# A change to a kernel

A Trainium2 kernel in raw Bass for eight cores. Each change is traced through the code before it is run; then its result is given, and at the end why.

## The inputs

From the reference program:

~~~python
D_MODEL = 1024
BATCH = 32
SEQ = 256
DEPTH = 1
DEC_BATCH = 8
DEC_SEQ = 1024
PAST_LEN = 256
GRID_W = 64
N_HEADS = 8
N_KV_HEADS = 2
HEAD_DIM = 64
GROUP = N_HEADS // N_KV_HEADS
ATTN_W = N_HEADS * HEAD_DIM
KV_W = N_KV_HEADS * HEAD_DIM
WINDOW = 128
ATTN_SCALE = HEAD_DIM ** -0.5
ROPE_BASE = 10000.0
ROPE_PAIRS_AXIS = HEAD_DIM // 4
D_RNN = 512
N_RNN_BLOCKS = 8
RNN_BLOCK = D_RNN // N_RNN_BLOCKS
CONV_W = 4
CONV_LEFT = 2
RG_C = 8.0
D_MIX = ATTN_W + D_RNN
D_IN = ATTN_W + 2 * KV_W + 2 * D_RNN
N_MOD = 6
PEER_HEADS = 8
N_KEYS = 128
N_EXPERTS = N_KEYS * N_KEYS
PEER_DQ = 256
PEER_TOPK = 16
PEER_BLOCK = 128
EPS = 1e-6
def setup_inputs(seed: int = 0) -> dict:
    key = jax.random.key(seed)
    ks = jax.random.split(key, 32)
    f32 = jnp.float32
    nrm = lambda k, shape, s: jax.random.normal(k, shape, f32) * s
    a0 = jax.random.uniform(ks[13], (DEPTH, 2, D_RNN), f32, 0.9, 0.999)
    sig = a0 ** (1.0 / RG_C)
    rg_lambda = jnp.log(sig) - jnp.log1p(-sig)
    return {
        "x_prompt": nrm(ks[0], (BATCH, SEQ, D_MODEL), 1.0),
        "x_sample": nrm(ks[1], (DEC_BATCH, DEC_SEQ, D_MODEL), 1.0),
        "cache_k": nrm(ks[2], (DEC_BATCH, DEPTH, PAST_LEN, N_KV_HEADS, HEAD_DIM), 1.0),
        "cache_v": nrm(ks[3], (DEC_BATCH, DEPTH, PAST_LEN, N_KV_HEADS, HEAD_DIM), 1.0),
        "state_rnn": nrm(ks[4], (DEC_BATCH, DEPTH, 2, D_RNN), 0.5),
        "c": nrm(ks[5], (DEC_BATCH, D_MODEL), 1.0),
        "c_ctx": nrm(ks[6], (D_MODEL,), 1.0),
        "w_mod": nrm(ks[7], (DEPTH, D_MODEL, N_MOD * D_MODEL), 0.5 * D_MODEL ** -0.5),
        "b_mod": nrm(ks[8], (DEPTH, N_MOD * D_MODEL), 0.02),
        "g_norm_mix": 1.0 + nrm(ks[9], (DEPTH, D_MODEL), 0.1),
        "g_norm_ffn": 1.0 + nrm(ks[10], (DEPTH, D_MODEL), 0.1),
        "w_in": nrm(ks[11], (DEPTH, D_MODEL, D_IN), D_MODEL ** -0.5),
        "conv_w": nrm(ks[12], (DEPTH, CONV_W, D_RNN), CONV_W ** -0.5),
        "conv_b": nrm(ks[14], (DEPTH, D_RNN), 0.02),
        "rg_w_a": nrm(ks[15], (DEPTH, 2, N_RNN_BLOCKS, RNN_BLOCK, RNN_BLOCK), RNN_BLOCK ** -0.5),
        "rg_b_a": nrm(ks[16], (DEPTH, 2, D_RNN), 0.02),
        "rg_w_i": nrm(ks[17], (DEPTH, 2, N_RNN_BLOCKS, RNN_BLOCK, RNN_BLOCK), RNN_BLOCK ** -0.5),
        "rg_b_i": nrm(ks[18], (DEPTH, 2, D_RNN), 0.02),
        "rg_lambda": rg_lambda,
        "attn_sink": nrm(ks[19], (DEPTH, N_HEADS), 0.5),
        "w_out": nrm(ks[20], (DEPTH, D_MIX, D_MODEL), D_MIX ** -0.5),
        "peer_w_query": nrm(ks[21], (DEPTH, D_MODEL, PEER_HEADS, PEER_DQ), D_MODEL ** -0.5),
        "peer_sub_keys": nrm(ks[22], (DEPTH, PEER_HEADS, 2, N_KEYS, PEER_DQ // 2), (PEER_DQ // 2) ** -0.5),
        "peer_u": nrm(ks[23], (DEPTH, N_EXPERTS, D_MODEL), D_MODEL ** -0.5),
        "peer_v": nrm(ks[24], (DEPTH, N_EXPERTS, D_MODEL), PEER_HEADS ** -0.5),
        "g_final": 1.0 + nrm(ks[25], (D_MODEL,), 0.1),
    }
~~~

## The kernel

This version passes the check below. Parts that the changes do not touch are left out, as marked.

~~~python
import numpy as np
from contextlib import ExitStack
import concourse.bass as bass
import concourse.mybir as mybir
from concourse.bass_utils import run_bass_kernel_spmd
F32 = mybir.dt.float32
BF16 = mybir.dt.bfloat16
I32 = mybir.dt.int32
U32 = mybir.dt.uint32
AF = mybir.ActivationFunctionType
ALU = mybir.AluOpType
AX = mybir.AxisListType
NCORES = 8
D = 1024
KC = 8
NT = 16
NTP = 8
SEQP = 256
SEQS = 1024
D_IN = 1792
ATTN_SCALE = 64 ** -0.5
EPS = 1e-6
NEXP = 16384
NG = 4
TPG = 4
TG = TPG * 128
NBLK = 128
GC = 8
NCH = NBLK // GC
LAG = 1
AT_NORM = lambda k: 2 + 6 * k
AT_QUERY = lambda c: 29 + 4 * c
AT_TOP = lambda k, step: (97, 114, 150, 186)[k] + (step if k == 0 else 2 * step)
AT_HOT = lambda k, b: (115, 151, 187, 223)[k] + (b * 36 // 16 if k < 3 else b * 19 // 16)
AT_FINAL = lambda k: 7 + 4 * k
LATE_CONV = 8
NXT = 3
LN_QUARTER = -2 * 0.6931471805599453
class Sems:
    def __init__(self, nc, es, at, final):
        self.nc, self.es, self.at, self.final = nc, es, at, final
        self.sem = {}
        self.count = {}
        self.passed = {}
    def _get(self, name):
        if name not in self.sem:
            self.sem[name] = self.es.enter_context(self.nc.semaphore("s_" + name))
            self.count[name] = 0
        return self.sem[name]
    def then_inc(self, inst, name, key=None, by=1):
        inst.then_inc(self._get(name), by)
        self.count[name] += by
        self.at[(name, key)] = self.count[name]
    def wait_ge(self, eng, name, key=None):
        value = self.at[(name, key)] if self.final else self.at.get((name, key), 1)
        if self.passed.get((eng.engine, name), 0) < value:
            eng.wait_ge(self._get(name), value)
            self.passed[(eng.engine, name)] = value
class Side:
    def __init__(self, gen):
        self.gen, self.at = gen, -1
    def run(self, blk):
        while self.gen is not None and self.at <= blk:
            self.at = next(self.gen, None)
            if self.at is None:
                self.gen = None
                self.at = 0
def build_nc():
    at = {}
    emit(at, False)
    return emit(at, True)
def emit(at, final):
    nc = bass.Bass("TRN2", target_bir_lowering=False)
    def din(name, shape, dt=F32):
        return nc.dram_tensor(name, list(shape), dt, kind="ExternalInput").ap()
    def dout(name, shape, dt=F32):
        return nc.dram_tensor(name, list(shape), dt, kind="ExternalOutput").ap()
# ... lines 78 to 109 left out
    uv16_d = nc.dram_tensor("uv16_scr", [NEXP, 2 * D], BF16, kind="Internal").ap()
    wq16_d = nc.dram_tensor("wq16_scr", [2048, D], BF16, kind="Internal").ap()
    gate_d = nc.dram_tensor("gate_scr", [NG, 16, 128, 128 * 32], BF16, kind="Internal").ap()
    mods_d = nc.dram_tensor("mods_scr", [2, 6144], F32, kind="Internal").ap()
    x1_d = nc.dram_tensor("x1_scr", [2048, D], F32, kind="Internal").ap()
    pe, act, dve, pool, sp = nc.tensor, nc.scalar, nc.vector, nc.gpsimd, nc.sync
    with ExitStack() as es:
        S = Sems(nc, es, at, final)
        def ps(stack, name, shape, dt=F32):
            return stack.enter_context(nc.psum_tensor("pp_" + name, list(shape), dt))
        def sb(stack, name, shape, dt=F32):
            return stack.enter_context(nc.sbuf_tensor("sb_" + name, list(shape), dt))
# ... lines 122 to 157 left out
            def load_wm(nb):
                if nb >= 4:
                    S.wait_ge(sp, "mods_mm", nb - 4)
                for hf in range(2):
                    S.then_inc(sp.dma_start(out=wm[nb % 4][:, hf * 4:(hf + 1) * 4, :],
                                      in_=wmod_v[:, hf * 4:(hf + 1) * 4, nb * 512:(nb + 1) * 512]),
                         f"wm{nb % 4}", nb, by=16)
# ... lines 165 to 175 left out
        def act_mods():
            S.wait_ge(act, "c_sink")
            S.then_inc(act.activation(out=esink[:], in_=sinkT[:], func=AF.Exp), "act_const", "esink")
            S.wait_ge(act, "c_fvec")
            S.then_inc(act.activation(out=rgtmp[:], in_=fvec[:, 36:44], func=AF.Exp, scale=-1.0), "act_const", "exp")
            S.wait_ge(act, "act_const", "exp")
            S.then_inc(act.activation(out=rgtmp[:], in_=rgtmp[:], func=AF.Ln, bias=1.0, scale=1.0), "act_const", "softplus")
            S.wait_ge(act, "c_cT")
            S.then_inc(act.activation(out=sgT[:], in_=cT[:], func=AF.Sigmoid), "act_const", "sgT")
        def dve_mods():
            S.wait_ge(dve, "act_const", "sgT")
            S.then_inc(dve.tensor_tensor(out=sT[:], in0=cT[:], in1=sgT[:], op=ALU.mult), "dve_const", "sT")
            S.wait_ge(dve, "c_bmod")
            for nb in range(12):
                S.wait_ge(dve, "mods_mm", nb)
                if nb >= 2:
                    S.wait_ge(dve, f"mods_out{nb % 2}", nb - 2)
                S.then_inc(dve.tensor_tensor(out=mrow[nb % 2][:], in0=psP[nb % 2][0:2, :],
                                       in1=bmod2[:, nb * 512:(nb + 1) * 512], op=ALU.add), "mods_row", nb)
        def pe_mods():
            S.wait_ge(pe, "dve_const", "sT")
            for nb in range(12):
                S.wait_ge(pe, f"wm{nb % 4}", nb)
                if nb >= 2:
                    S.wait_ge(pe, "mods_row", nb - 2)
                for kc in range(KC):
                    mm = pe.matmul(psP[nb % 2][0:2, :], lhsT=sT[:, 2 * kc:2 * kc + 2], rhs=wm[nb % 4][:, kc, :],
                                   start=(kc == 0), stop=(kc == KC - 1))
                S.then_inc(mm, "mods_mm", nb)
        def mods_over(eng):
            S.wait_ge(eng, "mods_out0", 10)
            S.wait_ge(eng, "mods_out1", 11)
        def sp_load_mods(which, stage, ga=True, pro=True):
            base = 0 if stage == "A" else 3 * D
            gsrc = gmix_d if stage == "A" else gffn_d
            def row(off):
                return mods_d[which:which + 1, base + off:base + off + D].to_broadcast([128, D])
            if ga:
                S.then_inc(sp.dma_start(out=GAb[:], in_=row(2 * D)), "m_ga", (stage, which), by=16)
            if pro:
                S.then_inc(sp.dma_start(out=SHb[:], in_=row(0)), "m_sh", (stage, which), by=16)
                S.then_inc(sp.dma_start(out=Gb[:], in_=row(D)), "m_g", (stage, which), by=16)
                S.then_inc(sp.dma_start(out=gtmp[:], in_=gsrc.to_broadcast([128, D])), "m_gt", (stage, which), by=16)
        def dve_load_mods(which, stage):
            S.wait_ge(dve, "m_g", (stage, which))
            S.wait_ge(dve, "m_gt", (stage, which))
            S.then_inc(dve.scalar_tensor_tensor(out=Gb[:], in0=Gb[:], scalar=1.0, in1=gtmp[:], op0=ALU.add, op1=ALU.mult),
                 "dve_mod", (stage, which))
# ... lines 224 to 231 left out
        PT = [sb(esA, f"PT{i}", [128, 5, 512], BF16) for i in range(2)]
# ... lines 233 to 292 left out
        CONV_AT = []
# ... lines 294 to 296 left out
        def convert(i):
            rows = slice(i // 2 * 1024, (i // 2 + 1) * 1024)
            src = (pu_d, pv_d)[i % 2]
            S.then_inc(pool.dma_start(out=uv16_d[rows, i % 2 * D:(i % 2 + 1) * D], in_=src[rows, :]), f"conv{i // 4}", by=16)
        def load_x(s, tl):
            r = s * 8 + tl
            if r >= NXT:
                S.wait_ge(sp, "xn", ((r - NXT) // 8, (r - NXT) % 8))
            src = xs_d if s else xp_d
            S.then_inc(sp.dma_start(out=xt[r % NXT][:], in_=src[tl * 128:(tl + 1) * 128, :]), f"xt{r % NXT}", r, by=16)
# ... lines 307 to 343 left out
        def residual_over(eng, s, tiles):
            for tl in tiles:
                S.wait_ge(eng, f"xo{tl}", ("out", s))
        def units(s):
            u = [("xr", nb, ch) for nb in range(2) for ch in range(4)]
            u += [("gy", nb, ch) for nb in range(2) for ch in range(4)]
            for nb in range(2):
                for p in range(5):
                    u += [("q", nb, p)] + ([("qs", nb, p)] if s else [])
            v = [("v", tl, 0) for tl in range(8)]
            if s == 0:
                for tl in range(8):
                    u.insert(10 + 3 * tl, v[tl])
                return u
            return u + v
        def wait_unit(eng, s, unit):
            what, i, j = unit
            if what == "v":
                S.wait_ge(eng, "kv", (s, i))
            elif what in ("q", "qs"):
                S.wait_ge(eng, "qk", (s, unit))
            else:
                S.wait_ge(eng, what, (s, i, j))
        def main_items(s):
            return [u for u in units(s) if u[0] not in ("xr", "qs")] + [("att", it, 0) for it in range(16)]
        AT_RG = lambda ch: 4 + 9 * ch
        def slots_of(s, b):
            if s == 0:
                return [(i, b // 2 * 2 + i, False) for i in range(2)]
            return [(i, b - 1 + i, False) for i in (0, 2, 1) if 0 <= b - 1 + i < 8] + [(3, 0, True), (4, 1, True)]
        def score_list(s):
            return [(it, sl) for it in range(16) for sl in slots_of(s, it // 2)]
        def pe_mixer():
            mods_over(pe)
            S.wait_ge(pe, "c_identb")
            for s in range(2):
                pe_front(s)
                pe_out(s)
        def pe_unit(s, x):
            what, i, j = units(s)[x]
            if x >= 2:
                wait_unit(pe, s, units(s)[x - 2])
            elif s == 1:
                S.wait_ge(pe, "o_mul", (0, 6, x))
            bank = psP[x % 2]
# ... lines 389 to 400 left out
        def pe_scores(s, it):
            b, kvh = it // 2, it % 2
            rows = slice(kvh * 64, kvh * 64 + 64)
            for sl in slots_of(s, b):
                n = score_list(s).index((it, sl))
                if n >= 3:
                    S.wait_ge(pe, "p_exp", (s, n - 3))
                place, kt, cached = sl
                keys = ckT if cached else kT
                S.then_inc(pe.matmul(psS_A[n % 3][:], lhsT=keys[rows, kt * 128:(kt + 1) * 128], rhs=qT[rows, :, b * 128:(b + 1) * 128],
                                     start=True, stop=True), "sc", (s, n))
# ... lines 412 to 425 left out
        def pe_turn(s, b):
            S.wait_ge(pe, "att_o", (s, 2 * b + 1))
            if b > 0:
                S.wait_ge(pe, "att_h", (s, b - 1))
            elif s == 1:
                S.wait_ge(pe, "rnn_t")
            for c in range(4):
                tp = pe.transpose(psTb[:, c * 128:(c + 1) * 128], ob[b % 2][:, c * 128:(c + 1) * 128], identb[:])
            S.then_inc(tp, "ot_tp", (s, b))
        def pe_front(s):
            def turn_in(tl):
                S.wait_ge(pe, "xn", (s, tl))
                if tl >= 2:
                    S.wait_ge(pe, "hm", (s, tl - 2))
                for kc in range(KC):
                    tp = pe.transpose(psSb[tl % 2][:, kc * 128:(kc + 1) * 128], xn[tl % 2][:, kc * 128:(kc + 1) * 128], identb[:])
                S.then_inc(tp, "tp", (s, tl))
# ... lines 443 to 482 left out
        def pe_rg(s):
            for ch in range(4):
                for k, (d, gate) in enumerate([(0, 0), (0, 1), (1, 0), (1, 1)]):
                    yield AT_RG(ch) + k - 1
                    S.wait_ge(pe, "xc", (s, ch))
                    for half in range(2):
                        if k > 0 or ch > 0:
                            S.wait_ge(pe, "rg_tanh", (s, ch, k - 1, half) if k > 0 else (s, ch - 1, 3, half))
                        elif s == 1:
                            S.wait_ge(pe, "o_mul", (0, 7, half))
                        S.then_inc(pe.matmul(psG[half][:], lhsT=rgw[:, (gate * 2 + d) * 4 + ch, :], rhs=xc[:, half * 512:(half + 1) * 512],
                                             start=True, stop=True), "rgp", (s, ch, k, half))
        def out_bank(tl, half):
            return (psP + psG)[(2 * tl + half) % 4]
# ... lines 497 to 513 left out
        def act_stats(xt, st, name, key):
            ss, rt, _ = st
            S.then_inc(act.activation(out=junk_act[:], in_=xt[:], func=AF.Square, accum_out=ss[:]), name + "_ss", key)
            S.wait_ge(act, name + "_ss", key)
            S.then_inc(act.activation(out=rt[:], in_=ss[:], func=AF.Sqrt, scale=1.0 / D, bias=EPS), name + "_rt", key)
        def act_mixer():
            mods_over(act)
            for s in range(2):
                act_front(s)
        def act_unit(s, x):
# ... lines 524 to 527 left out
            if what == "xr":
# ... lines 529 to 533 left out
                S.then_inc(act.activation(out=dst, in_=src, func=AF.Copy), "xr", (s, i, j))
            elif what == "gy":
                if s == 1:
                    residual_over(act, 0, (2, 3))
                S.then_inc(act.activation(out=gy[:, j, cols], in_=bank[:], func=AF.Gelu_apprx_tanh), "gy", (s, i, j))
            elif what == "q":
                S.then_inc(act.activation(out=kT[:, cols] if j == 4 else qT[:, j, cols], in_=bank[:], func=AF.Copy), "qk", (s, ("q", i, j)))
            elif what == "v":
                if s == 0 and i >= 4:
                    S.wait_ge(act, f"o_kv{i % 4}", ("v", i - 4))
# ... lines 544 to 548 left out
        def act_front(s):
            def stats(tl):
                r = s * 8 + tl
                S.wait_ge(act, f"xt{r % NXT}", r)
                if tl >= 2:
                    S.wait_ge(act, "st_rs", (s, tl - 2))
                act_stats(xt[r % NXT], st[tl % 2], "st", (s, tl))
            def hm_copy(tl):
                S.wait_ge(act, "tp", (s, tl))
                S.then_inc(act.activation(out=hm[:, :, tl * 128:(tl + 1) * 128],
                                          in_=psSb[tl % 2].rearrange("p (k t) -> p k t", k=KC), func=AF.Copy), "hm", (s, tl))
# ... lines 560 to 575 left out
            for t, item in enumerate(main_items(s)):
                what, i, j = item
                if what == "att":
# ... lines 579 to 585 left out
                    if i % 2 == 1 and i >= 3:
                        act_turned(s, (i - 3) // 2)
                elif not (s == 1 and what == "q"):
                    act_unit(s, units(s).index(item))
                rg.run(t)
            rg.run(1 << 30)
            act_turned(s, 7)
        def act_turned(s, b):
            S.wait_ge(act, "ot_tp", (s, b))
            S.then_inc(act.activation(out=hm[:, 0:4, b * 128:(b + 1) * 128],
                                      in_=psTb[:, 0:512].rearrange("p (c t) -> p c t", c=4), func=AF.Copy), "att_h", (s, b))
        def act_rg(s):
            S.wait_ge(act, "dve_const", "hb")
            for ch in range(4):
                for k, (d, gate) in enumerate([(0, 0), (0, 1), (1, 0), (1, 1)]):
# ... lines 601 to 603 left out
                    if ch > 0:
                        S.wait_ge(act, "rg_scan" if gate == 0 else "rg_out", (s, ch - 1, d) if gate == 0 else (s, ch - 1))
                    elif s == 1:
                        S.wait_ge(act, "o_add", (0, 7))
                        S.wait_ge(act, "rg_out", (0, 3))
# ... lines 609 to 623 left out
        def dve_mixer():
            mods_over(dve)
            S.wait_ge(dve, "act_const", "softplus")
            S.then_inc(dve.tensor_scalar(out=rgs[:, 0:8], in0=rgtmp[:], scalar1=-4.0, scalar2=None, op0=ALU.mult), "dve_const", "rgs4")
            S.then_inc(dve.tensor_scalar(out=rgs[:, 8:16], in0=rgtmp[:], scalar1=-8.0, scalar2=None, op0=ALU.mult), "dve_const", "rgs8")
            S.then_inc(dve.tensor_scalar(out=rgs[:, 16:24], in0=rgtmp[:], scalar1=-8.0, scalar2=LN_QUARTER, op0=ALU.mult, op1=ALU.add),
                       "dve_const", "rgsq")
            S.wait_ge(dve, "c_fvec")
            S.then_inc(dve.tensor_scalar(out=hb[:], in0=fvec[:, 20:36], scalar1=0.5, scalar2=None, op0=ALU.mult), "dve_const", "hb")
            for s in range(2):
                dve_front(s)
                dve_out(s)
        def dve_front(s):
# ... lines 637 to 643 left out
            for tl in range(8):
# ... lines 645 to 653 left out
                if tl >= 2:
                    S.wait_ge(dve, "tp", (s, tl - 2))
                elif s == 1:
                    S.wait_ge(dve, "tp", (0, 6 + tl))
                S.then_inc(dve.tensor_tensor(out=xn[tl % 2][:], in0=x[:], in1=SHb[:], op=ALU.add), "xn", (s, tl))
# ... lines 659 to 664 left out
            for t, item in enumerate(main_items(s)):
                what, i, j = item
                if what == "att":
# ... lines 668 to 671 left out
                    dve_att(s, i)
                elif s == 1 and what == "q":
                    x = units(s).index(item)
                    cols = slice(i * 512, (i + 1) * 512)
# ... lines 676 to 689 left out
        def dve_mask(s, it):
            if s == 0:
                return
            edge = [sl for sl in slots_of(s, it // 2) if sl[0] in (0, 2)]
            for sl in edge:
                S.wait_ge(dve, "p_exp", (s, score_list(s).index((it, sl))))
                pt = PT[it % 2][:, sl[0], :].rearrange("p (h q) -> p h q", h=4)
                m = dve.tensor_tensor(out=pt, in0=pt, in1=mask2[:, sl[0] // 2, :].unsqueeze(1).to_broadcast([128, 4, 128]), op=ALU.mult)
            S.then_inc(m, "p_mask", it)
        def dve_att(s, it):
# ... lines 700 to 709 left out
            if b >= 2:
                S.wait_ge(dve, "ot_tp", (s, b - 2))
            elif s == 1:
                S.wait_ge(dve, "ot_tp", (0, 6 + b))
            S.then_inc(dve.tensor_tensor(out=ob[b % 2][:, kvh * 256:(kvh + 1) * 256].rearrange("p (h x) -> p h x", h=4), in0=o[:, :, 0:64],
                                         in1=den[:].unsqueeze(2).to_broadcast([128, 4, 64]), op=ALU.mult), "att_o", (s, it))
        def dve_rg(s):
            S.wait_ge(dve, "c_st")
            for ch in range(4):
                yield AT_RG(ch) - 2 if ch > 0 else -1
                S.wait_ge(dve, "xr", (s, 1, ch))
                if ch > 0:
                    S.wait_ge(dve, "rgp", (s, ch - 1, 3, 1))
                    S.wait_ge(dve, "rg_b", (s, ch - 1, 1))
                elif s == 1:
                    S.wait_ge(dve, "rg_b", (0, 3, 1))
                def tap(j):
                    return xr_seq[:, ch, :, j:j + 256] if s == 0 else xr[:, ch, j:j + 1024]
# ... lines 728 to 735 left out
                S.wait_ge(dve, "rg_exp", (s, ch, 1, 1))
                S.then_inc(dve.tensor_scalar(out=rg_t[:], in0=rg_t[:], scalar1=0.25, scalar2=None, op0=ALU.min), "rg_b", ("min", s, ch))
                if s == 0:
                    af = rg_a[:, 0, :].rearrange("p (s t) -> p s t", s=4)
# ... lines 740 to 783 left out
        def mixer_over(eng):
            residual_over(eng, 1, range(8))
            for i in range(4):
                S.wait_ge(eng, f"o_kv{i}", ("v", 4 + i))
            S.wait_ge(eng, "o_rn")
# ... lines 789 to 793 left out
        U = [sb(esB, f"U{i}", [128, KC, 128], BF16) for i in range(4)]
        V = [sb(esB, f"V{i}", [128, GC, 512], BF16) for i in range(3)]
        Wc = [sb(esB, f"Wc{i}", [128, 16, GC, 32], BF16) for i in range(2)]
        gl = [sb(esB, f"gl{i}", [128, 2, TG], BF16) for i in range(2)]
        P = [sb(esB, f"P{i}", [128, GC, TG], BF16) for i in range(2)]
# ... lines 799 to 803 left out
        x1t = sb(esB, "x1t", [128, D])
        h2b = [sb(esB, f"h2b{i}", [128, D], BF16) for i in range(2)]
        stB = [sb(esB, f"stB{j}", [128, 1]) for j in range(3)]
        qc = [sb(esB, f"qc{i}", [128, TG], BF16) for i in range(2)]
        sc2 = sb(esB, "sc2", [128, TPG, 128])
        v16 = sb(esB, "v16", [128, TPG, 16, 16])
        i16 = sb(esB, "i16", [128, TPG, 16, 16], U32)
        i16f = sb(esB, "i16f", [128, 16, 16], BF16)
        i16x = sb(esB, "i16x", [128, 8, 16, 16], BF16)
        iota16 = sb(esB, "iota16", [128, 16, 16], BF16)
        cand = sb(esB, "cand", [128, 8, 136])
        esE = ExitStack()
        eq = sb(esE, "eq", [128, 8, 16, 16], BF16)
        esE.close()
        cand2 = sb(esB, "cand2", [128, 8, 136])
        best = sb(esB, "best", [128, 8, 16])
        pos = sb(esB, "pos", [128, 8, 16], U32)
        pit = sb(esB, "pit", [128, 8, 16], U32)
        pjt = sb(esB, "pjt", [128, 8, 16], U32)
        pif = sb(esB, "pif", [128, 8, 16], BF16)
        pjf = sb(esB, "pjf", [128, 8, 16], BF16)
        ijg = [sb(esB, f"ijg{i}", [128, 3, 128]) for i in range(2)]
        ijgT = sb(esB, "ijgT", [128, 3, 128], BF16)
        gsum = sb(esB, "gsum", [128, 8])
        hotA = [sb(esB, f"hotA{i}", [128, 2, 128, 4], BF16) for i in range(2)]
        hotB = [sb(esB, f"hotB{i}", [128, 2, 128, 4], BF16) for i in range(2)]
        Wst = [sb(esB, f"Wst{i}", [128, 128, 32], BF16) for i in range(2)]
        esB.close()
        psU = [ps(es, f"psU{i}", [128, TG]) for i in range(2)]
        psV = [ps(es, f"psV{i}", [128, 512]) for i in range(2)]
        psW = [ps(es, f"psW{i}", [128, 512]) for i in range(2)]
        psR = ps(es, "psR", [128, 512])
        psS = ps(es, "psS", [128, 512])
        psRb = psR[:].bitcast(BF16)
        def piece(n):
            q = n - GC - LAG
            if q < 0 or q >= NG * NBLK:
                return None
            if q // GC % NCH == NCH - 1:
                return q // GC, q % 2, q % GC // 2
            return q // GC, (q % GC) // TPG, q % TPG
        def piece_at(ch, cols, k):
            j = 2 * k + cols if ch % NCH == NCH - 1 else cols * TPG + k
            return ch * GC + j + GC + LAG
        def last_piece(ch, half):
            return piece_at(ch, half, TPG - 1)
        N_ALL = NG * NBLK + GC + LAG
        def passes(block, route, final):
            first = [Side(r) for r in route(0)]
            for h in range(2 * NBLK):
                for r in first:
                    r.run(h)
            for r in first:
                r.run(1 << 30)
            ahead = []
            behind = None
            for n in range(N_ALL + GC):
                g, blk = n // NBLK, n % NBLK
                if blk == 0:
                    for r in ahead:
                        r.run(1 << 30)
                    ahead = [Side(r) for r in route(g + 1)] if g + 1 < NG else []
                    behind = Side(final(g - 1)) if g > 0 else None
                for half in range(2):
                    block(n, half)
                    if behind:
                        behind.run(2 * blk + half)
                    for r in ahead:
                        r.run(2 * blk + half)
            if behind:
                behind.run(1 << 30)
        def x1_tile(g, k):
            return x1t[:] if g else acc[:, k, :]
        def sp_experts():
            mixer_over(sp)
            S.then_inc(sp.dma_start(out=GFb[:], in_=gfin_d.to_broadcast([128, D])), "c_gfb", by=16)
            sp_load_mods(0, "B")
            def load_u(n):
                if n >= 4:
                    S.wait_ge(sp, "umm", n - 4)
                b = n % NBLK
                S.wait_ge(sp, f"conv{b // 16}")
                S.then_inc(sp.dma_start(out=U[n % 4][:], in_=uv16_d[b * 128:(b + 1) * 128, 0:D].rearrange("p (k e) -> p k e", k=KC)),
                           f"U{n % 4}", n, by=16)
            def load_v(ch, half):
                i = (2 * ch + half) % 3
                if 2 * ch + half >= 3:
                    p = 2 * ch + half - 3
                    S.wait_ge(sp, "vmm", last_piece(p // 2, p % 2))
                r = (ch % NCH) * GC * 128
                S.wait_ge(sp, f"conv{ch % NCH // 2}")
                S.then_inc(sp.dma_start(out=V[i][:], in_=uv16_d[r:r + GC * 128, D + half * 512:D + (half + 1) * 512]
                                        .rearrange("(b j) d -> j b d", j=128)), f"V{i}", (ch, half), by=16)
            def load_w(ch):
                g = ch // NCH
                if ch >= 2:
                    S.wait_ge(sp, "pm", (ch - 2) * GC + GC - 1)
                for i in range(2):
                    S.wait_ge(sp, f"o_W{i}", (g, 14 + i))
                S.then_inc(sp.dma_start(out=Wc[ch % 2][:].rearrange("p s i t -> p s (i t)"),
                                        in_=gate_d[g, :, :, (ch % NCH) * 256:(ch % NCH) * 256 + 256].rearrange("s j x -> j s x")),
                           f"Wc{ch % 2}", ch, by=16)
            wq_at = {AT_QUERY(c) // 2 - 4: c for c in range(16)}
            S.wait_ge(sp, "wq_conv")
            for c in range(16):
                load_wq(0, c)
            for n in range(3):
                load_u(n)
            load_w(0)
            for n in range(NG * NBLK):
                if n + 3 < NG * NBLK:
                    load_u(n + 3)
                ch = n // GC
                if n % GC == 1:
                    load_v(ch, 0)
                if n % GC == 5:
                    load_v(ch, 1)
                if n % GC == (6 if (ch + 1) % NCH == 0 else 2) and ch + 1 < NG * NCH:
                    load_w(ch + 1)
                if n // NBLK + 1 < NG and n % NBLK in wq_at:
                    load_wq(n // NBLK + 1, wq_at[n % NBLK])
        def load_wq(g, c):
            if g * 16 + c >= 3:
                p = g * 16 + c - 3
                S.wait_ge(sp, "qmm", (p // 16, p % 16))
            S.then_inc(sp.dma_start(out=wq[(g * 16 + c) % 3][:], in_=wq16_d[c * 128:(c + 1) * 128, :].rearrange("p (k e) -> p k e", k=KC)),
                       f"wq{(g * 16 + c) % 3}", (g, c), by=16)
        def pool_route(g):
            yield 0
            if g == 2:
                S.wait_ge(pool, "h2b", (1, TPG - 1))
                S.wait_ge(pool, "dve_mod", ("B", 0))
                row = mods_d[1:2, 3 * D:6 * D]
                S.then_inc(pool.dma_start(out=SHb[:], in_=row[:, 0:D].to_broadcast([128, D])), "m_sh2", by=16)
                S.then_inc(pool.dma_start(out=Gb[:], in_=row[:, D:2 * D].to_broadcast([128, D])), "m_g2", by=16)
            for k in range(TPG):
                yield max(0, AT_NORM(k) - 3)
                t = g * TPG + k
                if g > 0 and k > 0:
                    S.wait_ge(pool, "h2b", (g, k - 1))
                elif g > 1:
                    S.wait_ge(pool, "h2b", (g - 1, TPG - 1))
                S.then_inc(pool.dma_start(out=x1_tile(g, k), in_=x1_d[t * 128:(t + 1) * 128, :]), f"x1t{k}", g, by=16)
            if g == 0:
                S.then_inc(pool.dma_start(out=skT[:], in_=skT_d.rearrange("p (a b) -> p a b", a=16)), "c_skT", by=16)
                S.then_inc(pool.dma_start(out=iota16[:], in_=iota_d.rearrange("p (j x) -> p j x", j=16)), "c_iota", by=16)
                S.then_inc(pool.dma_start(out=iota128[:], in_=iotab_d.rearrange("p (i t) -> p i t", t=4)), "c_iotab", by=16)
                for i in range(32 - LATE_CONV, 32):
                    convert(i)
        def pool_hot(g):
            for w in range(16):
                k, q = w // 4, w % 4
                yield AT_HOT(k, q * 4 + 3) + 5
                S.wait_ge(pool, "wev", (g, k, q * 8 + 7))
                S.then_inc(pool.dma_start(out=gate_d[g, w, :, :], in_=Wst[w % 2][:].rearrange("p i t -> p (i t)")),
                           f"o_W{w % 2}", (g, w), by=16)
        def pool_final(g):
            for k in range(TPG):
                yield max(0, AT_FINAL(k) - 8)
                t = g * TPG + k
                if t > 0:
                    S.wait_ge(pool, "yt", ("add", (t - 1) // TPG, (t - 1) % TPG))
                S.then_inc(pool.dma_start(out=xf[:], in_=x1_d[t * 128:(t + 1) * 128, :]), "xf", (g, k), by=16)
                yield AT_FINAL(k) + 3
                S.wait_ge(pool, "yt", (g, k))
                dst = ys_d[(t - NTP) * 128:(t - NTP + 1) * 128, :] if t >= NTP else yp_d[t * 128:(t + 1) * 128, :]
                S.then_inc(pool.dma_start(out=dst, in_=yt[:]), "o_y", (g, k), by=16)
                if g == 1 and k == TPG - 1:
                    S.wait_ge(pool, "yt", ("ga", g, k))
                    S.then_inc(pool.dma_start(out=GAb[:], in_=mods_d[1:2, 5 * D:6 * D].to_broadcast([128, D])), "m_ga2", by=16)
        def pool_experts():
            mixer_over(pool)
            passes(lambda n, half: None, lambda g: [pool_route(g), pool_hot(g)], pool_final)
        def pe_route(g):
            for k in range(TPG):
                yield AT_NORM(k) + 7
                t = g * TPG + k
                S.wait_ge(pe, "c_identb")
                S.wait_ge(pe, "h2b", (g, k))
                if k > 0:
                    S.wait_ge(pe, "h2T", (g, k - 1))
                elif g > 0:
                    S.wait_ge(pe, "ijgT", (g - 1, TPG - 1))
                for kc in range(KC):
                    tp = pe.transpose(psRb[:, kc * 128:(kc + 1) * 128], h2b[t % 2][:, kc * 128:(kc + 1) * 128], identb[:])
                S.then_inc(tp, "h2tp", (g, k))
            S.wait_ge(pe, "c_skT")
            def query(c):
                S.wait_ge(pe, f"wq{(g * 16 + c) % 3}", (g, c))
                S.wait_ge(pe, "h2T", (g, TPG - 1))
                if c > 0:
                    S.wait_ge(pe, "qc", (g, c - 1))
                for kc in range(KC):
                    mm = pe.matmul(psR[:], lhsT=wq[(g * 16 + c) % 3][:, kc, :], rhs=h2T[g % 2][:, kc, :], start=(kc == 0), stop=(kc == KC - 1))
                S.then_inc(mm, "qmm", (g, c))
            for c in range(16):
                yield AT_QUERY(c)
                query(c)
                yield AT_QUERY(c) + 3
                S.wait_ge(pe, "qc", (g, c))
                if c > 0:
                    S.wait_ge(pe, "top", ("r", g, c - 1, TPG - 1))
                elif g > 0:
                    S.wait_ge(pe, "top", ("r", g - 1, 15, TPG - 1))
                for k in range(TPG):
                    mm = pe.matmul(psS[:, k * 128:(k + 1) * 128], lhsT=qc[c % 2][:, k * 128:(k + 1) * 128], rhs=skT[:, c, :],
                                   start=True, stop=True)
                S.then_inc(mm, "smm", (g, c))
        def pe_hot(g):
            for k in range(TPG):
                yield AT_HOT(k, 0)
                S.wait_ge(pe, "gate", (g, k))
                if k > 0:
                    S.wait_ge(pe, "ijgT", (g, k - 1))
                else:
                    S.wait_ge(pe, "qc", (g, 15))
                for i in range(3):
                    tp = pe.transpose(psR[:, i * 128:(i + 1) * 128], ijg[k % 2][:, i, :], ident[:])
                S.then_inc(tp, "ijgtp", (g, k))
                for b in range(32):
                    yield AT_HOT(k, b // 2) + 3
                    w = (g * TPG + k) * 32 + b
                    S.wait_ge(pe, "hot", (g, k, b // 2))
                    if w >= 2:
                        S.wait_ge(pe, "wev", ((w - 2) // 128, (w - 2) // 32 % TPG, (w - 2) % 32))
                    for tt in range(4):
                        mm = pe.matmul(psW[w % 2][:, tt * 128:(tt + 1) * 128], lhsT=hotB[w // 2 % 2][:, w % 2, :, tt],
                                       rhs=hotA[w // 2 % 2][:, w % 2, :, tt], start=True, stop=True)
                    S.then_inc(mm, "wmm", (g, k, b))
        def pe_block(n, half):
            if half == 0:
                pe_first(n)
            else:
                pe_second(n)
        def pe_first(n):
            g = n // NBLK
            if g >= NG:
                return
            S.wait_ge(pe, f"U{n % 4}", n)
            S.wait_ge(pe, "h2T", (g, TPG - 1))
            if n >= 2:
                S.wait_ge(pe, "gelu", n - 2)
            for kc in range(KC):
                mm = pe.matmul(psU[n % 2][:], lhsT=U[n % 4][:, kc, :], rhs=h2T[g % 2][:, kc, :],
                               start=(kc == 0), stop=(kc == KC - 1))
            S.then_inc(mm, "umm", n)
        def pe_second(n):
            pc = piece(n)
            if pc is None:
                return
            ch, cols, k = pc
            S.wait_ge(pe, "pm", ch * GC + GC - 1)
            S.wait_ge(pe, f"V{(2 * ch + cols) % 3}", (ch, cols))
            if piece(n - 2):
                S.wait_ge(pe, "vev", n - 2)
            for b in range(GC):
                mm = pe.matmul(psV[n % 2][:], lhsT=P[ch % 2][:, b, k * 128:(k + 1) * 128], rhs=V[(2 * ch + cols) % 3][:, b, :],
                               start=(b == 0), stop=(b == GC - 1))
            S.then_inc(mm, "vmm", n)
        def pe_experts():
            mixer_over(pe)
            passes(pe_block, lambda g: [pe_route(g), pe_hot(g)], lambda g: iter(()))
        def act_route(g):
            for k in range(TPG):
                yield AT_NORM(k) + 1
                S.wait_ge(act, f"x1t{k}", g)
                if g * TPG + k > 0:
                    S.wait_ge(act, "sB_rs", (g, k - 1) if k > 0 else (g - 1, TPG - 1))
                act_stats(x1_tile(g, k), stB, "sB", (g, k))
                yield AT_NORM(k) + 8
                S.wait_ge(act, "h2tp", (g, k))
                if g >= 2:
                    S.wait_ge(act, "umm", (g - 1) * NBLK - 1)
                S.then_inc(act.activation(out=h2T[g % 2][:, :, k * 128:(k + 1) * 128],
                                          in_=psRb.rearrange("p (k t) -> p k t", k=KC), func=AF.Copy), "h2T", (g, k))
            for c in range(16):
                yield AT_QUERY(c) + 1
                S.wait_ge(act, "qmm", (g, c))
                if c >= 2:
                    S.wait_ge(act, "smm", (g, c - 2))
                elif g > 0:
                    S.wait_ge(act, "smm", (g - 1, 14 + c))
                S.then_inc(act.activation(out=qc[c % 2][:], in_=psR[:], func=AF.Copy), "qc", (g, c))
            for k in range(TPG):
                yield from act_top(g, k)
        def act_top(g, k):
            yield AT_TOP(k, 8)
            i16v = i16f[:].rearrange("p (h s) x -> p h s x", s=2)
            for half in range(2):
                if half == 1:
                    yield AT_TOP(k, 14)
                    S.wait_ge(act, "sel", ("eqb", g, k, 0))
                else:
                    S.wait_ge(act, "i16f", (g, k))
                    if g * TPG + k > 0:
                        S.wait_ge(act, "sel", ("eqb", g, k - 1, 1) if k > 0 else ("eqb", g - 1, TPG - 1, 1))
                S.then_inc(act.activation(out=i16x[:], in_=i16v[:, :, half, :].unsqueeze(3).to_broadcast([128, 8, 16, 16]), func=AF.Copy),
                           "i16x", (g, k, half))
                if half == 0:
                    yield AT_TOP(k, 12)
                    act_gate(g, k)
        def act_gate(g, k):
            S.wait_ge(act, "gate", ("gsub", g, k))
            S.then_inc(act.activation(out=ijg[k % 2][:, 2, :], in_=ijg[k % 2][:, 2, :], func=AF.Exp), "gexp", (g, k))
        def act_hots(g):
            for k in range(TPG):
                yield from act_hot(g, k)
        def act_hot(g, k):
            yield AT_HOT(k, 0)
            S.wait_ge(act, "ijgtp", (g, k))
            if g * TPG + k > 0:
                S.wait_ge(act, "hot", (g, k - 1, 15) if k > 0 else (g - 1, TPG - 1, 15))
            S.then_inc(act.activation(out=ijgT[:], in_=psR[:, 0:384].rearrange("p (i t) -> p i t", i=3), func=AF.Copy),
                       "ijgT", (g, k))
            for b in range(32):
                yield AT_HOT(k, b // 2) + 3
                w = (g * TPG + k) * 32 + b
                S.wait_ge(act, "wmm", (g, k, b))
                q = w // 8
                if q >= 2:
                    S.wait_ge(act, f"o_W{q % 2}", ((q - 2) // 16, (q - 2) % 16))
                t0 = (b % 8) * 4
                S.then_inc(act.activation(out=Wst[q % 2][:, :, t0:t0 + 4], in_=psW[w % 2][:].rearrange("p (t i) -> p i t", t=4),
                                          func=AF.Copy), "wev", (g, k, b))
        def act_block(n, half):
            if half == 0 and n < NG * NBLK:
                S.wait_ge(act, "umm", n)
                if n >= 4:
                    S.wait_ge(act, "pm", n // 2 * 2 - 3)
                S.then_inc(act.activation(out=gl[n // 2 % 2][:, n % 2, :], in_=psU[n % 2][:], func=AF.Gelu_apprx_tanh), "gelu", n)
        def act_final(g):
            for k in range(TPG):
                yield AT_FINAL(k) + 1
                S.wait_ge(act, "yt", ("add", g, k))
                if g * TPG + k > 0:
                    S.wait_ge(act, "sF_rs", (g, k - 1) if k > 0 else (g - 1, TPG - 1))
                act_stats(yt, stF, "sF", (g, k))
        def act_experts():
            mixer_over(act)
            passes(act_block, lambda g: [act_route(g), act_hots(g)], act_final)
        def dve_route(g):
            for k in range(TPG):
                yield AT_NORM(k) + 3
                t = g * TPG + k
                S.wait_ge(dve, "sB_rt", (g, k))
                S.then_inc(dve.reciprocal(out=stB[2][:], in_=stB[1][:]), "sB_rs", (g, k))
                if k == 0 and g == 0:
                    dve_load_mods(0, "B")
                    S.wait_ge(dve, "m_sh", ("B", 0))
                    S.wait_ge(dve, "dve_mod", ("B", 0))
                if k == 0 and g == 2:
                    S.wait_ge(dve, "m_g2")
                    S.wait_ge(dve, "m_sh2")
                    S.then_inc(dve.scalar_tensor_tensor(out=Gb[:], in0=Gb[:], scalar=1.0, in1=gtmp[:], op0=ALU.add, op1=ALU.mult),
                               "dve_mod", ("B", 1))
                    S.wait_ge(dve, "dve_mod", ("B", 1))
                S.wait_ge(dve, "sB_rs", (g, k))
                if t > 0:
                    S.wait_ge(dve, "h2b", (g, k - 1) if k > 0 else (g - 1, TPG - 1))
                S.then_inc(dve.scalar_tensor_tensor(out=x1_tile(g, k), in0=x1_tile(g, k), scalar=stB[2][:, 0:1], in1=Gb[:], op0=ALU.mult,
                                                    op1=ALU.mult), "h2b", ("gain", g, k))
                S.wait_ge(dve, "h2b", ("gain", g, k))
                if t >= 2:
                    S.wait_ge(dve, "h2tp", ((t - 2) // TPG, (t - 2) % TPG))
                S.then_inc(dve.tensor_tensor(out=h2b[t % 2][:], in0=x1_tile(g, k), in1=SHb[:], op=ALU.add), "h2b", (g, k))
            for c in range(16):
                yield AT_QUERY(c) + 4
                S.wait_ge(dve, "smm", (g, c))
                if g > 0 and c == 0:
                    S.wait_ge(dve, "i16f", (g - 1, TPG - 1))
                for k in range(TPG):
                    S.then_inc(dve.max(out=v16[:, k, c, 0:8], in_=psS[:, k * 128:(k + 1) * 128]), "top", ("a", g, c, k))
                yield AT_QUERY(c) + 5
                for k in range(TPG):
                    S.wait_ge(dve, "top", ("a", g, c, k))
                    S.then_inc(dve.max_index(out=i16[:, k, c, 0:8], in_max=v16[:, k, c, 0:8], in_values=psS[:, k * 128:(k + 1) * 128]),
                               "top", ("i", g, c, k))
                yield AT_QUERY(c) + 6
                for k in range(TPG):
                    if c > 0:
                        S.wait_ge(dve, "top", ("j", g, c - 1, k))
                    S.then_inc(dve.match_replace(out=sc2[:, k, :], in_to_replace=v16[:, k, c, 0:8],
                                                 in_values=psS[:, k * 128:(k + 1) * 128], imm_value=-1e30), "top", ("r", g, c, k))
                yield AT_QUERY(c) + 7
                for k in range(TPG):
                    S.wait_ge(dve, "top", ("r", g, c, k))
                    S.then_inc(dve.max(out=v16[:, k, c, 8:16], in_=sc2[:, k, :]), "top", ("b", g, c, k))
                yield AT_QUERY(c) + 8
                for k in range(TPG):
                    S.wait_ge(dve, "top", ("b", g, c, k))
                    S.then_inc(dve.max_index(out=i16[:, k, c, 8:16], in_max=v16[:, k, c, 8:16], in_values=sc2[:, k, :]),
                               "top", ("j", g, c, k))
            for k in range(TPG):
                yield from dve_top(g, k)
        def dve_hots(g):
            for k in range(TPG):
                yield from dve_hot(g, k)
        def dve_top(g, k):
            yield AT_TOP(k, 0)
            S.wait_ge(dve, "top", ("j", g, 15, TPG - 1))
            if k > 0:
                S.wait_ge(dve, "sel", (g, k - 1, 1))
            elif g > 0:
                S.wait_ge(dve, "sel", (g - 1, TPG - 1, 1))
            if g * TPG + k > 0:
                S.wait_ge(dve, "i16x", (g, k - 1, 1) if k > 0 else (g - 1, TPG - 1, 1))
            S.then_inc(dve.tensor_copy(out=i16f[:], in_=i16[:, k]), "i16f", (g, k))
            vv = v16[:, k].rearrange("p (h s) x -> p h s x", s=2)
            S.then_inc(dve.tensor_tensor(out=cand[:, :, 0:16], in0=vv[:, :, 0, 0:1].to_broadcast([128, 8, 16]), in1=vv[:, :, 1, :],
                                         op=ALU.add), "cand", (g, k, 0))
            S.then_inc(dve.tensor_tensor(out=cand[:, :, 16:136].rearrange("p h (i j) -> p h i j", i=15),
                                         in0=vv[:, :, 0, 1:16].unsqueeze(3).to_broadcast([128, 8, 15, 8]),
                                         in1=vv[:, :, 1, 0:8].unsqueeze(2).to_broadcast([128, 8, 15, 8]), op=ALU.add),
                       "cand", (g, k, 1))
            S.wait_ge(dve, "cand", (g, k, 1))
            for h in range(8):
                if h % 4 == 0:
                    yield AT_TOP(k, 1 + h // 4)
                S.then_inc(dve.max(out=best[:, h, 0:8], in_=cand[:, h, :]), "best", ("a", g, k, h))
            for h in range(8):
                if h % 4 == 0:
                    yield AT_TOP(k, 3 + h // 4)
                S.wait_ge(dve, "best", ("a", g, k, h))
                S.then_inc(dve.max_index(out=pos[:, h, 0:8], in_max=best[:, h, 0:8], in_values=cand[:, h, :]), "best", ("i", g, k, h))
            for h in range(8):
                if h % 4 == 0:
                    yield AT_TOP(k, 5 + h // 4)
                S.then_inc(dve.match_replace(out=cand2[:, h, :], in_to_replace=best[:, h, 0:8], in_values=cand[:, h, :],
                                             imm_value=-1e30), "best", ("r", g, k, h))
            for h in range(8):
                if h % 4 == 0:
                    yield AT_TOP(k, 7 + h // 4)
                S.wait_ge(dve, "best", ("r", g, k, h))
                S.then_inc(dve.max(out=best[:, h, 8:16], in_=cand2[:, h, :]), "best", ("b", g, k, h))
            for h in range(8):
                if h % 4 == 0:
                    yield AT_TOP(k, 9 + h // 4)
                S.wait_ge(dve, "best", ("b", g, k, h))
                S.then_inc(dve.max_index(out=pos[:, h, 8:16], in_max=best[:, h, 8:16], in_values=cand2[:, h, :]),
                           "best", ("j", g, k, h))
            yield AT_TOP(k, 11)
            S.wait_ge(dve, "best", ("j", g, k, 7))
            if g * TPG + k > 1:
                S.wait_ge(dve, "ijgtp", (g, k - 2) if k > 1 else (g - 1, k + 2))
            gw = ijg[k % 2][:, 2, :].rearrange("p (h x) -> p h x", h=8)
            S.then_inc(dve.tensor_tensor(out=gw, in0=best[:], in1=best[:, :, 0:1].to_broadcast([128, 8, 16]), op=ALU.subtract),
                       "gate", ("gsub", g, k))
            S.then_inc(dve.tensor_single_scalar(out=pit[:], in_=pos[:], scalar=3, op=ALU.logical_shift_right), "dec", (g, k, 0))
            S.then_inc(dve.tensor_single_scalar(out=pjt[:], in_=pos[:], scalar=7, op=ALU.bitwise_and), "dec", (g, k, 1))
            S.wait_ge(dve, "dec", (g, k, 0))
            S.then_inc(dve.tensor_scalar(out=pif[:], in0=pit[:], scalar1=1.0, scalar2=0.0, op0=ALU.subtract, op1=ALU.max),
                       "dec", (g, k, 2))
            S.then_inc(dve.tensor_scalar(out=pjf[:], in0=pit[:], scalar1=1.0, scalar2=8.0, op0=ALU.is_equal, op1=ALU.mult),
                       "dec", (g, k, 3))
            S.wait_ge(dve, "dec", (g, k, 3))
            S.then_inc(dve.tensor_tensor(out=pjf[:], in0=pjf[:], in1=pjt[:], op=ALU.add), "dec", (g, k, 4))
            S.wait_ge(dve, "c_iota")
            for half, pf in enumerate((pif, pjf)):
                yield AT_TOP(k, 12 + 3 * half)
                S.wait_ge(dve, "dec", (g, k, 2 if half == 0 else 4))
                if half == 1:
                    S.wait_ge(dve, "sel", (g, k, 0))
                S.then_inc(dve.tensor_tensor(out=eq[:], in0=pf[:].unsqueeze(2).to_broadcast([128, 8, 16, 16]),
                                             in1=iota16[:].unsqueeze(1).to_broadcast([128, 8, 16, 16]), op=ALU.is_equal),
                           "sel", ("eqa", g, k, half))
# ... lines 1269 to 1292 left out
        def dve_hot(g, k):
            for b in range(16):
                yield AT_HOT(k, b) + 1
                w = (g * TPG + k) * 16 + b
                S.wait_ge(dve, "c_iotab")
# ... lines 1298 to 1300 left out
                def tokens(x):
                    return ijgT[:, x, b * 8:(b + 1) * 8].rearrange("p (q t) -> p q t", q=2).unsqueeze(2).to_broadcast([128, 2, 128, 4])
# ... lines 1303 to 1350 left out
        def dve_experts():
            mixer_over(dve)
            passes(dve_block, lambda g: [dve_route(g), dve_hots(g)], dve_final)
        def sp_program():
            sp_mods()
            sp_mixer()
            sp_experts()
            S.wait_ge(sp, "o_y", (NG - 1, TPG - 1))
        def pool_program():
            pool_mixer()
            pool_experts()
        def pe_program():
            pe_mods()
            pe_mixer()
            pe_experts()
        def act_program():
            act_mods()
            act_mixer()
            act_experts()
        def dve_program():
            dve_mods()
            dve_mixer()
            dve_experts()
# ... lines 1374 to 1379 left out
def _consts():
# ... lines 1381 to 1384 left out
    inv = (np.float32(10000.0) ** (-np.arange(16, dtype=np.float32) / np.float32(16))).astype(np.float32)
    ang = np.concatenate([row[:, None] * inv, col[:, None] * inv], axis=-1).astype(np.float32)
    c = np.cos(ang).astype(np.float32).T
    s = np.sin(ang).astype(np.float32).T
    cosT = np.concatenate([c, c, c, c], axis=0)
    sinT = np.concatenate([-s, s, -s, s], axis=0)
    ki = np.arange(128)[:, None]
    qi = np.arange(128)[None, :]
    L = (qi <= ki).astype(np.float32)
    U = (ki <= qi).astype(np.float32)
    mask2 = np.concatenate([L, U], axis=1)
    iota16 = np.tile(np.repeat(np.arange(16, dtype=np.float32), 16)[None, :], (128, 1))
    iota128 = np.tile(np.repeat(np.arange(128, dtype=np.float32), 4)[None, :], (128, 1))
    return dict(ident=ident, cosT=np.ascontiguousarray(cosT), sinT=np.ascontiguousarray(sinT), mask2=mask2,
                iota16=iota16, iota128=iota128)
_NC_CACHE = {}
def kernel(x_prompt, x_sample, cache_k, cache_v, state_rnn, c, c_ctx, w_mod, b_mod,
           g_norm_mix, g_norm_ffn, w_in, conv_w, conv_b, rg_w_a, rg_b_a, rg_w_i, rg_b_i,
           rg_lambda, attn_sink, w_out, peer_w_query, peer_sub_keys, peer_u, peer_v, g_final):
    f = lambda a: np.ascontiguousarray(np.asarray(a, dtype=np.float32))
    x_prompt, x_sample = f(x_prompt), f(x_sample)
    consts = _consts()
    def colT(v):
        v = f(v).reshape(-1, 128)
        return np.ascontiguousarray(v.T)
# ... lines 1410 to 1425 left out
    sinkT = np.tile(sink[None, :], (128, 1))
# ... lines 1427 to 1459 left out
    R = res.results
# ... lines 1461 to 1467 left out
~~~

## The check

Each version is built for the chip and then run in the instruction-level simulator with its race detector on. The run must end, and the outputs must be finite and agree with the reference within bounds. A version can fail by a data race, a semaphore race, a deadlock, NaN or inf, wrong values, a read of memory that it has not written, or a refusal by the build. The simulator fills memory that was never written with NaN and refuses most reads of bytes that still belong to an earlier tile. The race detector takes semaphore waits and drains, with what follows from them, as order. Queue order serves between TensorE's matmuls and transposes, except in the row-tile case below; on another engine it does not order a compute instruction's write after an earlier compute instruction's read, whatever the distance. It also counts as data races, when nothing orders them, two engines on one PSUM bank and 32-partition quadrant, reads included; two matmuls from different row tiles of one tiling mode into one bank and quadrant; and two Pool instructions in which different Q7 cores both read or both write the same 16 partitions, the cores being counted from each operand's start partition. A wait on an engine's compute instruction covers its earlier compute instructions. Most reads of SBUF or PSUM bytes last written under another tensor's name are refused, padding included.

## Change 1, to the kernel above

~~~diff
--- before.py
+++ after.py
@@ -950,13 +950,6 @@
                 S.then_inc(pool.dma_start(out=iota128[:], in_=iotab_d.rearrange("p (i t) -> p i t", t=4)), "c_iotab", by=16)
                 for i in range(32 - LATE_CONV, 32):
                     convert(i)
-        def pool_hot(g):
-            for w in range(16):
-                k, q = w // 4, w % 4
-                yield AT_HOT(k, q * 4 + 3) + 5
-                S.wait_ge(pool, "wev", (g, k, q * 8 + 7))
-                S.then_inc(pool.dma_start(out=gate_d[g, w, :, :], in_=Wst[w % 2][:].rearrange("p i t -> p (i t)")),
-                           f"o_W{w % 2}", (g, w), by=16)
         def pool_final(g):
             for k in range(TPG):
                 yield max(0, AT_FINAL(k) - 8)
@@ -973,7 +966,7 @@
                     S.then_inc(pool.dma_start(out=GAb[:], in_=mods_d[1:2, 5 * D:6 * D].to_broadcast([128, D])), "m_ga2", by=16)
         def pool_experts():
             mixer_over(pool)
-            passes(lambda n, half: None, lambda g: [pool_route(g), pool_hot(g)], pool_final)
+            passes(lambda n, half: None, lambda g: [pool_route(g)], pool_final)
         def pe_route(g):
             for k in range(TPG):
                 yield AT_NORM(k) + 7
@@ -1125,6 +1118,11 @@
                 t0 = (b % 8) * 4
                 S.then_inc(act.activation(out=Wst[q % 2][:, :, t0:t0 + 4], in_=psW[w % 2][:].rearrange("p (t i) -> p i t", t=4),
                                           func=AF.Copy), "wev", (g, k, b))
+                if b % 8 == 7:
+                    w = k * 4 + b // 8
+                    S.wait_ge(act, "wev", (g, k, b))
+                    S.then_inc(act.dma_start(out=gate_d[g, w, :, :], in_=Wst[w % 2][:].rearrange("p i t -> p (i t)")),
+                               f"o_W{w % 2}", (g, w), by=16)
         def act_block(n, half):
             if half == 0 and n < NG * NBLK:
                 S.wait_ge(act, "umm", n)
~~~

### Trace

1. Hunks in order.
 (a) `pool_hot` is removed: Pool's waits on `wev`, the DMAs from `Wst[0..1]` to `gate_d[g, w]`, and the increments of `o_W0`/`o_W1`.
 (b) `pool_experts` gives `passes` only `[pool_route(g)]`.
 (c) `act_hot` gains, at `b % 8 == 7`, a wait on `wev`, a DMA from `Wst[w % 2]` to `gate_d[g, w]`, and the increment of `o_W{w % 2}` by 16. It also reassigns the name `w`.

2. The new index in (c). The Activation writer uses `q = w // 8` with `w = (g * TPG + k) * 32 + b`, so q = g*16 + k*4 + b//8.
 - First store, g=0 k=0 b=7: q=0, new w=0, buffer `Wst[0]`, key (0,0).
 - Middle, g=1 k=2 b=15: q = 16+8+1 = 25, new w=9, both odd, `Wst[1]`, key (1,9).
 - Last, g=3 k=3 b=31: q=63, new w=15, `Wst[1]`, key (3,15).
 Since 16 is even, q % 2 equals w % 2 throughout. The name `w` is recomputed at the top of each trip before use, so the reassignment does not leak. Names and keys are the ones that `load_w` waits for, `(g, 14 + i)`.

3. Does the DMA read `Wst` only when all eight slices are written? Slices t0 = 0, 4, ..., 28 are written by ACTIVATEs on the same queue, and issue alone would not prove completion. `S.wait_ge(act, "wev", (g, k, b))` stands directly before the DMA. For g=0 k=0 b=7 the value is 8, and a wait on an engine's compute instruction covers its earlier compute instructions. That closes the read after write.

4. Is `Wst` overwritten while its DMA is in flight? For q >= 2 the code waits `o_W{q % 2}` at key `((q - 2) // 16, (q - 2) % 16)`. At q=2 the key is (0,0), value 16 on `o_W0`; at q=25 it is (1,7), the 12th store on `o_W1`, value 192. The wait precedes the first ACTIVATE of that fill. The same wait also holds back the next DMA on the same semaphore until the previous one has posted all 16, so `o_W0` and `o_W1` never have two transfers in flight.

5. Is the DMA legal from the Activation queue? Both sides are BF16, no cast, no transpose, no accumulate, SBUF to DRAM, so it is a plain transfer. Each of 128 rows is 4096 × 2 = 8192 contiguous bytes, and 128 rows over 16 engines is far from 65,535 descriptors. It is legal.

6. Can Activation block itself? It waits on `wev` of an ACTIVATE that it has already queued, and on `o_W` of a DMA that it issued two fills earlier. `load_w(0)` on SP waits `o_W0` at (0,14) and `o_W1` at (0,15). Route 0 runs to its end before the first block in `passes`, so those stores do not depend on `Wc`. For later groups the stores depend on `wmm` and `wev`, not on the group's own `Wc`. No cycle appears.

7. The removed waits of (a). Each group's `pool_hot` held Pool on `("wev", (g, k, q * 8 + 7))` up to `(g, 3, 31)`. In `passes`, `first` held both generators of route 0 and ran them to the end by `r.run(1 << 30)` before `ahead` received route 1. So Pool formerly waited for `wev (0, 3, 31)` before any instruction of `pool_route(1)`. That wev follows the hot matmuls, the gates, the queries, `h2T (0, 3)`, and hence every use of the group 0 x1 tiles. Does any Pool instruction after it rest on that order?

8. `pool_route(0)` after the change. `if g > 0 and k > 0` is false and `elif g > 1` is false for all four k, so no wait is emitted. DMAs issue into `acc[:, 0..3, :]` with `x1t0`..`x1t3`, each +16, key g=0. Then come `skT`, `iota16`, `iota128` and `convert(24)`..`convert(31)`; the printed `convert` holds no wait. The second generator of route 0 is gone.

9. `pool_route(1)` next. At n=0, `blk == 0`, so `ahead = [Side(r) for r in route(1)]` and `behind` is None. Its first yields are 0 and `max(0, AT_NORM(0) - 3)` = max(0, -1) = 0, so both pass in the first half-block. `if g == 2` is skipped. For k=0: `g > 0 and k > 0` is false, `g > 1` is false. No wait is emitted, and the DMA into `x1t` issues with `x1t0`, key 1, reaching 32.

10. Is anything left between the two increments of `x1t0`? The `block` function of Pool returns None, and `pool_final` starts only for g=1 blocks. Between group 0's `x1t0` DMA and group 1's `x1t0` DMA Pool has no wait at all. Both transfers can be in flight on one semaphore.

11. Who waits on it? `act_route(0)` emits `S.wait_ge(act, "x1t0", 0)`, value 16, then `act_stats(x1_tile(0, 0), ...)` reads `acc[:, 0, :]`. The second transfer's +1 increments from early engines can fill the count before every engine of the first has landed. The Trainium skill's DMA page states exactly this hazard for two DMAs in flight that share a semaphore, and wants one semaphore per in-flight slot. Issue order on the queue does not help, since the 16 engines finish independently. The second increment is also not ordered after the wait for 16. This is a semaphore race, with possibly stale `acc` behind it.

12. Do the bytes of the second transfer collide too? It writes `x1t`, while group 0 uses `acc`, so the two writes are disjoint; x1t's first touch is this load. The fault lies in the semaphore, not directly in that buffer.

13. Other tiles: for g=1, k=1 Pool waits `h2b (1, 0)`, which follows group 0's uses through the Vector chain, so `x1t1` at 32 is ordered after its wait at 16. For g=2, k=0 Pool waits `h2b (1, 3)`. Only `x1t0` between groups 0 and 1 loses its order.

14. `pool_final`: `xf` loads wait on `yt` `add` of the previous tile, and the stores on `yt`; `GAb` waits on `yt` `ga`. These do not name `wev`. `dve_final` is left out and its waits are not judged.

15. Weighing: the new Activation store is sound in index, ordering and legality. The removal takes away the only order between group 0's `x1t0` wait and group 1's `x1t0` increment. That is met at the start of the expert stage and holds on the emitted program itself. The forecast is a semaphore race on `x1t0`; stale values or a data race on `acc` could only follow from it.

Verdict before the run: it fails with a semaphore race (chance of passing: 5 in 100).

### Result

The version failed with a semaphore race.

~~~text
SemaphoreRace: Pool (I-1892) increments semaphore 185:s_x1t0 from 16 to 32 and is not ordered after Activation (I-18861)'s wait for it >= 16, which can be met by Pool (I-1877) (incremented it to 16) and also by this update: on hardware the wait may pass after either.
~~~

## Trying a fix

Steps 8 to 11 found it: I-1877 is group 0's x1t0 load (to 16), I-1892 group 1's (to 32), I-18861 Activation's wait for 16. The repair can order I-1892 after that wait; h2b (0, 3) does so and extends the existing guard to g=1.

~~~diff
--- before.py
+++ after.py
@@ -942,5 +942,5 @@
                 if g > 0 and k > 0:
                     S.wait_ge(pool, "h2b", (g, k - 1))
-                elif g > 1:
+                elif g > 0:
                     S.wait_ge(pool, "h2b", (g - 1, TPG - 1))
                 S.then_inc(pool.dma_start(out=x1_tile(g, k), in_=x1_d[t * 128:(t + 1) * 128, :]), f"x1t{k}", g, by=16)
~~~

Vector's h2b (0, 3) follows sB_rt (0, 3), which Activation issues after its wait for x1t0 at 16, so the increment to 32 becomes ordered. Pool has already issued every group 0 load and convert, so the new wait closes no cycle. No count or space changes. Later x1t loads keep their h2b waits, and the finals keep their yt waits. The left-out dve_final could hide a second dependence on the removed wev wait, a small risk. Chance of passing: 90 in 100.

The patched version passed the check.

The run confirms that the extended guard cures the race and that the rest of change 1 passes with it; the patched version was not run on a chip. The new wait is less order than Pool had before the change. Against the failed version, it holds group 1's first x1 load, and what Pool issues after it, until `h2b (0, 3)`. The forecast's mention of the left-out `dve_final` was a guess, and no second fault showed. No other printed place needs the same mend.

## Why change 1 failed

The rule behind the message: an increment that a wait does not count must be ordered after that wait, or after the increments that it counts. The Trainium skill's DMA page also says that two DMAs in flight on one semaphore can meet an earlier count before the first has landed.

Before change 1, `wev` up to `(0, 3, 31)` gave that order, as step 7 explains. By that page a chip could read stale `acc`, though the DMAs queued between may make the overlap less likely. That is inferred; neither version was run on a chip.

The trace in hindsight. The forecast was right, and by the real cause. Steps 7 to 11 decided it, and they hold. Recounted: q=25 gives key `(1, 7)`, the 12th store on `o_W1`, 192; a row is 8192 bytes; `AT_NORM(0) - 3` is -1. Step 14 leaves `dve_final` unjudged, since it is left out. The patched version keeps the Activation store, so the simulator accepts the ordering argued in steps 2 to 6. The possible stale `acc` of step 15 follows from the same race, and the patched version does not have it.

To carry over. When a DMA stream with its waits moves to another engine, check which later DMAs on the old queue relied on those waits, above all a second DMA that increments a semaphore whose earlier count another engine still waits for.
